# A change to a kernel

A Trainium2 kernel in Tile. Each change is traced through the code before it is run; then its result is given, and at the end why.

## The inputs

From the reference program:

~~~python
D_MODEL = 1024
BATCH = 1
SEQ = 512
DEPTH = 2
DEC_BATCH = 8
DEC_SEQ = 1
PAST_LEN = 4096
PAGE_SIZE = 128
CHUNK = 128
CONV_K = 4
EPS = 1e-6
RET_H = 4
RET_DK = D_MODEL // 8
RET_DV = D_MODEL // 4
RET_QK = RET_H * RET_DK
RET_V = RET_H * RET_DV
ROPE_THETA = 10000.0
ML_H = 4
ML_DH = D_MODEL // 4
ML_W = ML_H * ML_DH
SSM_H = 16
SSM_P = D_MODEL // 16
SSM_W = SSM_H * SSM_P
SSM_G = 4
SSM_N = 128
SSM_CONV_DIM = SSM_W + 2 * SSM_G * SSM_N
MEM_LEN = 256
MEM_H = 4
MEM_DH = D_MODEL // MEM_H
D_FF = 4 * D_MODEL
N_RET = 2 * RET_QK + 2 * RET_V
N_ML = 3 * ML_W + 2 * ML_H
N_SSM = SSM_W + SSM_CONV_DIM + SSM_H
N_GATE = 3 * D_MODEL
N_IN = N_RET + N_ML + N_SSM + N_GATE
kernel_name = 'hybrid_retention_mlstm_ssd_decoder_step'
~~~

The reference program's inputs, by name, type and shape:

~~~text
x_prompt: float32 [1, 512, 1024]
x_sample: float32 [8, 1, 1024]
mem_prompt: float32 [1, 256, 1024]
state_ret: float32 [2, 8, 4, 128, 256]
state_mlstm_C: float32 [2, 8, 4, 256, 256]
state_mlstm_n: float32 [2, 8, 4, 256]
state_mlstm_m: float32 [2, 8, 4]
state_mlstm_conv: float32 [2, 8, 3, 1024]
state_ssm: float32 [2, 8, 16, 64, 128]
state_ssm_conv: float32 [2, 8, 3, 2048]
cache_mem_k: float32 [2, 8, 256, 4, 256]
cache_mem_v: float32 [2, 8, 256, 4, 256]
norm_mix_w: float32 [2, 1024]
w_in: float32 [2, 1024, 12312]
ret_norm_w: float32 [2, 1024]
ml_conv_w: float32 [2, 4, 1024]
ml_conv_b: float32 [2, 1024]
ml_wq: float32 [2, 4, 256, 256]
ml_wk: float32 [2, 4, 256, 256]
ml_gate_b: float32 [2, 8]
ml_norm_w: float32 [2, 1024]
ssm_conv_w: float32 [2, 4, 2048]
ssm_conv_b: float32 [2, 2048]
ssm_dt_bias: float32 [2, 16]
ssm_A_log: float32 [2, 16]
ssm_D: float32 [2, 16]
ssm_norm_w: float32 [2, 1024]
w_br_ret: float32 [2, 1024, 1024]
w_br_ml: float32 [2, 1024, 1024]
w_br_ssm: float32 [2, 1024, 1024]
w_out_mix: float32 [2, 1024, 1024]
norm_mem_w: float32 [2, 1024]
mem_wq: float32 [2, 1024, 1024]
mem_wk: float32 [2, 1024, 1024]
mem_wv: float32 [2, 1024, 1024]
mem_wo: float32 [2, 1024, 1024]
norm_mlp_w: float32 [2, 1024]
mlp_w1: float32 [2, 1024, 4096]
mlp_w2: float32 [2, 4096, 1024]
norm_f_w: float32 [1024]
~~~

## The kernel

This version passes the check below. Parts that the changes do not touch are left out, as marked.

~~~python
from contextlib import ExitStack
import numpy as np
import concourse.bass as bass
import concourse.tile as tile
from concourse import mybir
from concourse._compat import with_exitstack
F32 = mybir.dt.float32
F32R = mybir.dt.float32r
I32 = mybir.dt.int32
AF = mybir.ActivationFunctionType
ALU = mybir.AluOpType
D = 1024
L = 512
NB = 8
T = L + NB
HF = T // 2
NT = 8
DEPTH = 2
C = 128
NC = L // C
PAST = 4096
EPS = 1e-6
ML = 256
EXT = 3 + T + 4 * NB
# ... lines 25 to 90 left out
def tile_trunk(ctx: ExitStack, tc: tile.TileContext, I, O):
    nc = tc.nc
    V, A, PE, G = nc.vector, nc.scalar, nc.tensor, nc.gpsimd
    ld, st_ = nc.sync, nc.sync
    const = ctx.enter_context(tc.tile_pool(name="const", bufs=1))
    wp = ctx.enter_context(tc.tile_pool(name="wp", bufs=1))
    act = ctx.enter_context(tc.tile_pool(name="act", bufs=1))
    un = ctx.enter_context(tc.tile_pool(name="un", bufs=1))
    sm = ctx.enter_context(tc.tile_pool(name="sm", bufs=1))
    psp = ctx.enter_context(tc.tile_pool(name="psp", bufs=2, space=bass.MemoryType.PSUM))
    psa = ctx.enter_context(tc.tile_pool(name="psa", bufs=4, space=bass.MemoryType.PSUM))
    dram = ctx.enter_context(tc.tile_pool(name="dram", bufs=1, space=bass.MemoryType.DRAM))
# ... lines 103 to 109 left out
    class Stream:
        def __init__(self, label, gen, delay=0.0):
            self.label, self.gen, self.done = label, gen, False
            self.ready = clk[0] + delay
            streams.append(self)
        def step(self):
            was, ph[0] = ph[0], self.label
            try:
                self.ready = clk[0] + next(self.gen)
            except StopIteration:
                self.done = True
                streams.remove(self)
            ph[0] = was
# ... lines 123 to 133 left out
    def mm(out, lhsT, rhs, start, stop):
        PE.matmul(out, lhsT=lhsT, rhs=rhs, start=start, stop=stop)
        n = 1
        for d in rhs.shape[1:]:
            n *= d
        clk[0] += (n / 2400.0 if rhs.dtype == F32R else max(n, 16) / 600.0) + 0.003
    def tr(out, in_, identity):
        PE.transpose(out=out, in_=in_, identity=identity)
        clk[0] += 0.06
    def soon():
        return tc.high_priority(offset=EOFF)
    def tl(pool, shape, tag, bufs=None, dt=F32):
        return pool.tile(shape, dt, tag=tag, name=nm(tag), bufs=bufs)
    def pa(shape=(128, 512)):
        return psa.tile(list(shape), F32, tag="pa", name=nm("pa"))
    ctx.enter_context(tc.manual_schedule(engines={mybir.EngineType.PE}))
    ident = const.tile([128, 128], F32, name="ident")
    ld.dma_start(out=ident, in_=I["ident"])
    rcol = const.tile([128, 16], F32, name="rcol")
    ld.dma_start(out=rcol, in_=I["rcol"])
    ones = const.tile([128, 128], F32, name="ones")
    V.memset(ones, 1.0)
# ... lines 156 to 179 stand in the diff
    def pieces(pairs):
        r = []
        for t in pairs:
            for k in range(2):
                r.append((t[:, 0, k, :], t[:, 1, k, :]))
# ... lines 185 to 218 left out
    def mmacc(ps, wl, xl, k0=0, k1=None, half=None):
# ... lines 220 to 230 left out
        ps = psp.tile([128, 2, 512], F32, tag="pp", name=nm("pp"))
# ... lines 232 to 236 left out
        A.activation(out=hi, in_=src, func=AF.Copy)
        V.tensor_tensor(out=lo, in0=src, in1=hi.bitcast(F32), op=ALU.subtract)
# ... lines 239 to 256 left out
    def rms_cols(srcs, ccol, eps):
        ps = pa()
        w = onesc[:, ccol:ccol + 1]
        for c in range(4):
            for i, s in enumerate(srcs):
                mm(ps[:, c:c + 1], lhsT=s[:, c * C:(c + 1) * C], rhs=w, start=(i == 0), stop=(i == len(srcs) - 1))
        for i, s in enumerate(srcs):
            mm(ps[:, 4:4 + NB], lhsT=w.to_broadcast([128, 128]), rhs=s[:, L:T], start=(i == 0), stop=(i == len(srcs) - 1))
        v = tl(sm, [128, 4 + NB], "rmsv", 2)
        V.tensor_scalar(out=v, in0=ps[:, 0:4 + NB], scalar1=eps, scalar2=None, op0=ALU.add)
        return rsqrt(v, 4 + NB)
    def diag_cols(r):
        dg = tl(un, [128, 4, 128], "E", 2)
        V.tensor_tensor(out=dg, in0=ident.unsqueeze(1).to_broadcast([128, 4, 128]),
                        in1=r[:, 0:4].unsqueeze(2).to_broadcast([128, 4, 128]), op=ALU.mult)
        return dg, r[:, 4:4 + NB]
    def bcast_diag(dg):
        p1 = pa()
        mm(p1, lhsT=ones, rhs=dg.rearrange("p a b -> p (a b)"), start=True, stop=True)
# ... lines 276 to 279 left out
        A.activation(out=rb[:, 0:L], in_=p1, func=AF.Copy)
        V.tensor_copy(out=rb[:, L:T], in_=d[1])
# ... lines 282 to 286 left out
        def tile(self, j):
            tag, n, o = (("ucp", 4, 0), ("pD", 2, 4), ("ktok", 2, 6))[0 if j < 4 else 1 if j < 6 else 2]
            if j == o:
                self.base[tag] = tl(un, [128, n, T], tag, 1)
            self.t[j] = self.base[tag][:, j - o, :]
            return self.t[j]
    class SumSq:
        def __init__(self):
            self.acc = None
        def add(self, x):
            if self.acc is None:
                self.acc = tl(un, [128, T], "Sst", 1)
                A.activation(out=self.acc, in_=x, func=AF.Square)
            else:
                t = tl(un, [128, T], "yb", 2)
                A.activation(out=t, in_=x, func=AF.Square)
                V.tensor_tensor(out=self.acc, in0=self.acc, in1=t, op=ALU.add)
# ... lines 304 to 309 stand in the diff
            for q in range(2):
                stg = tl(un, [128, 2, T], "st" if 2 * i + q < 3 else "qw", 3 if 2 * i + q < 3 else 1).rearrange("p a b -> p (a b)")[:, 0:512]
                with tc.high_priority(offset=WOFF):
                    ld.dma_start(out=stg, in_=I["memT"][:, 4 * i + 2 * q:4 * i + 2 * q + 2, :].rearrange("p a b -> p (a b)"))
                split(stg.rearrange("p (a b) -> p a b", a=2), mp[i][:, 0, 2 * q:2 * q + 2, :], mp[i][:, 1, 2 * q:2 * q + 2, :])
# ... lines 315 to 333 left out
        ps = psp.tile([128, 2, 512], F32, tag="pp", name=nm("pp"))
# ... lines 335 to 344 left out
    def layer(l, mp, load_x):
        nonlocal cols
        cols = tl(const, [128, NCOL], "cols", 2)
        ld.dma_start(out=cols, in_=I["cols"][l])
        acol = tl(const, [128, 1], "acol", 2)
        A.activation(out=acol[64:80], in_=cols[64:80, COLO["spec"] + 1:COLO["spec"] + 2], func=AF.Exp)
        V.tensor_scalar(out=acol[64:80], in0=acol[64:80], scalar1=-1.0, scalar2=None, op0=ALU.mult)
        nwr = tl(const, [128, 16], "nwr", 2)
        V.tensor_scalar(out=nwr[:, 0:8], in0=cols_of("retn"), scalar1=0.5, scalar2=None, op0=ALU.mult)
        V.tensor_scalar(out=nwr[:, 8:16], in0=cols_of("mln"), scalar1=0.5, scalar2=None, op0=ALU.mult)
        dhalf = tl(const, [128, 8], "dhalf", 2)
        V.tensor_scalar(out=dhalf, in0=cols_of("dexp"), scalar1=0.5, scalar2=None, op0=ALU.mult)
# ... lines 357 to 377 left out
        ps = proj(l, ("spec",), hx)
# ... lines 379 to 384 left out
        A.activation(out=e, in_=z, func=AF.Abs)
        A.activation(out=e, in_=e, func=AF.Exp, scale=-1.0)
        V.tensor_scalar(out=w_, in0=e, scalar1=1.0, scalar2=None, op0=ALU.add)
        A.activation(out=sp, in_=w_, func=AF.Ln)
        V.scalar_tensor_tensor(out=w_, in0=w_, scalar=-1.0, in1=e, op0=ALU.add, op1=ALU.subtract)
        V.scalar_tensor_tensor(out=sp, in0=z, scalar=0.0, in1=sp, op0=ALU.max, op1=ALU.add)
        V.tensor_tensor(out=sp, in0=sp, in1=w_, op=ALU.subtract)
# ... lines 392 to 394 left out
        cum = R2[64:80, 0, :]
        dt = sp[64:80, :]
        RT1 = R3[:, 0, :]
        RT2 = R3[:, 1, :]
        mm_ = R4[0:4, 0, :]
# ... lines 400 to 406 left out
        ld.dma_start(out=m0, in_=I["s_mlm"][l])
        colT = tl(un, [128, NC, 4, 16], "colT", 1)
        colD = tl(un, [128, NC, 2, 16], "colD", 1)
        scm = tl(sm, [128, 4, 32], "scm", 1)
        scs = tl(sm, [128, 2, 8, 8], "scs", 1)
        scd = tl(sm, [128, 4, 16], "scd", 1)
        def g_rows():
# ... lines 414 to 420 left out
            a = RT1[0:4, 0:L]
            V.tensor_tensor(out=a, in0=z[0:4, 0:L], in1=bb[:, 0:L], op=ALU.subtract)
            V.memset(mst, 0.0)
            for c in range(NC):
                s = slice(c * C, (c + 1) * C)
                V.tensor_tensor_scan(out=mm_[:, s], data0=ones[0:4, :], data1=a[:, s], initial=mst[:, c:c + 1], op0=ALU.mult, op1=ALU.max)
                e1 = (c + 1) * C
                V.tensor_tensor(out=mst[:, c + 1:c + 2], in0=mm_[:, e1 - 1:e1], in1=bb[:, e1 - 1:e1], op=ALU.add)
# ... lines 429 to 445 stand in the diff
            for c in range(NC):
                s = slice(c * C, (c + 1) * C)
                A.activation(out=ew[:, s], in_=cum[:, s], func=AF.Exp, scale=-1.0, bias=cend[:, c:c + 1])
            V.scalar_tensor_tensor(out=RT2[32:48, 0:L], in0=ew[:, 0:L], scalar=0.5, in1=dt[:, 0:L], op0=ALU.mult, op1=ALU.mult)
            A.activation(out=sms[:, 0:8], in_=dta[:, L:T], func=AF.Exp)
            V.tensor_scalar(out=sms[:, 8:16], in0=dt[:, L:T], scalar1=0.5, scalar2=None, op0=ALU.mult)
            A.activation(out=sms[:, 16:20], in_=cend, func=AF.Exp)
# ... lines 453 to 461 left out
            st_.dma_start(out=O["mlm_p"][l], in_=mst[:, NC:NC + 1])
            dgf = tl(un, [128, 256], "junk", 1)
            G.memset(dgf[:, 0:128], 0.0)
            dgm = dgf[0:4, 0:128].rearrange("p (a b) -> p a b", a=4)
            V.tensor_tensor(out=dgm, in0=smm.unsqueeze(1).to_broadcast([4, 4, 32]),
                            in1=ident[0:4, 0:4].unsqueeze(2).to_broadcast([4, 4, 32]), op=ALU.mult)
            yield 11.21
            ct = pa([128, NC, 128])
# ... lines 470 to 475 stand in the diff
            V.tensor_copy(out=colD, in_=ct[:, :, 0:64].rearrange("p c (q r) -> p c q r", q=2)[:, :, :, 0:16])
            pb = pa()
            mm(pb[:, 0:128], lhsT=ones, rhs=dgf[:, 0:128], start=True, stop=True)
            V.tensor_copy(out=scm.rearrange("p a b -> p (a b)"), in_=pb[:, 0:128])
            yield 9.01
            dsf = tl(un, [128, 256], "junk", 1)
            G.memset(dsf[:, 0:192], 0.0)
# ... lines 483 to 494 left out
            mm(pb[:, 0:64], lhsT=ones, rhs=dsf[:, 128:192], start=True, stop=True)
            V.tensor_copy(out=scd.rearrange("p a b -> p (a b)"), in_=pb[:, 0:64])
        s_rows = Stream("sp.", g_rows(), 10.78)
        cst = tl(un, [128, 24, 27], "cst", 1)
        ld.dma_start(out=cst.rearrange("p a b -> p (a b)"), in_=I["s_conv"][l])
        rr = [0]
        def new_rows(slot=None):
            if slot is None:
# ... lines 503 to 508 stand in the diff
            return t, t[:, 0:n * NB].rearrange("p (a b) -> p a b", a=n)
        def tok_rows(parts, scale=None, slot=None):
            n = len(parts)
            ps = pa()
            for i, p in enumerate(parts):
                tr(out=ps[:, i * 128:(i + 1) * 128], in_=p, identity=ident)
            r = new_rows(slot)
            w = n * 128
            s = 1.0 if scale is None else scale
            A.activation(out=r[0:NB, 0:w], in_=ps[0:NB, 0:w], func=AF.Copy, scale=s)
# ... lines 519 to 530 stand in the diff
        cs = tl(un, [128, 2080], "ucp", 1)
        ld.dma_start(out=cs[:, 0:2 * T + 512], in_=I["rtab"])
        cosT, sinT = cs[:, 0:T], cs[:, T:2 * T]
        retE = cs[:, 2 * T:2 * T + 512].rearrange("p (h t) -> p h t", h=4)
        ysr = tl(sm, [128, 2, 4, NB], "ys", 2)
        sgs = tl(sm, [128, 2, 4, NB], "sgs", 2)
        def rope(out, ps, scale):
# ... lines 538 to 560 left out
        def proj_R(h):
            ph[0] = "Rp."
            v = tl(un, [128, 2, EXT], "pB", 1)
            for i in range(2):
                ps = proj(l, ("in", OFF_V + 256 * h + 128 * i), hx)
                with soon():
                    A.activation(out=h2(v[:, i, 0:T]), in_=ps, func=AF.Copy)
            qk = tl(un, [128, 2, EXT], "pA", 1)
            ps = proj(l, ("in", OFF_K + 128 * h), hx)
            rope(qk[:, 1, 0:T], ps, float(np.float32(128.0 ** -0.5)))
            ps = proj(l, ("in", OFF_Q + 128 * h), hx)
            rope(qk[:, 0, 0:T], ps, None)
            sg = tl(un, [128, 2, T], "pC", 2)
            for i in range(2):
# ... lines 575 to 584 stand in the diff
                ps = pa([128, 2, 256])
                for cc in range(2):
                    for i in range(2):
                        c = 2 * c2 + cc
                        tr(out=ps[:, cc, i * 128:(i + 1) * 128], in_=src[:, i, c * C:(c + 1) * C], identity=ident)
                evac(c2, ps)
        def g_int_R(h, v, qk, sg, yps):
            q, k = qk[:, 0, :], qk[:, 1, :]
# ... lines 593 to 609 left out
            S = None
            for c in range(NC):
# ... lines 612 to 623 left out
                S = S2
# ... lines 625 to 636 left out
        def normalise(h, ysb, mv, rs, gt, kind, yps):
            nb = tl(sm, [128, NC], "nb", 2)
# ... lines 639 to 651 left out
            for i in range(2):
# ... lines 653 to 655 left out
                yb = keep[:, i, :] if stash else tl(un, [128, T], "yb", 2)
# ... lines 657 to 663 left out
                if not stash:
                    to_pair(yp, i, yb[:, 0:L])
            if stash:
                yield from unstash(keep, "br0", h, yps, slice(0, L))
        def unstash(keep, flag, h, yps, sl):
            while not flags[flag]:
                yield 0.5
            yps[h] = pair("y")
# ... lines 672 to 705 stand in the diff
            for i in range(2):
                mm(ps[:, 0:32], lhsT=ones, rhs=ys[:, i, :, :].rearrange("p a b -> p (a b)"), start=(i == 0), stop=(i == 1))
            yf = ys.rearrange("p i a b -> p i (a b)")
            V.scalar_tensor_tensor(out=yf, in0=ps[:, 0:32].unsqueeze(1).to_broadcast([128, 2, 32]), scalar=-1.0 / 256, in1=yf, op0=ALU.mult, op1=ALU.add)
# ... lines 710 to 769 left out
        def conv(ps, ti, wname, wi_, bname, out):
# ... lines 771 to 780 left out
            A.activation(out=c, in_=ext[:, 0:CV], func=AF.Identity, scale=col(wname, 4 * wi_), bias=col(bname, wi_))
# ... lines 782 to 784 left out
            A.activation(out=th, in_=c, func=AF.Tanh, scale=0.5)
            V.scalar_tensor_tensor(out=out, in0=th, scalar=1.0, in1=c, op0=ALU.add, op1=ALU.mult)
        def smp_cols(t):
# ... lines 788 to 797 stand in the diff
            ucp = tl(un, [128, 2, 2, T], "ucp", 1, F32R)
            for i in range(2):
# ... lines 800 to 802 left out
                split(c2[:, 0:L], ucp[:, 0, i, 0:L], ucp[:, 1, i, 0:L])
                s8 = smp_cols(c2)
                V.tensor_copy(out=ucp[:, 0, i, L:T], in_=s8)
# ... lines 806 to 822 left out
            for w in range(2):
                for i in range(2):
# ... lines 825 to 827 left out
                    for j in range(2):
                        ps = pa()
                        mmacc(ps, [(hi[:, s], lo[:, s]) for s in sl], xl, half=j)
                        with soon():
                            if j == 0:
                                A.activation(out=o[:, j, :], in_=ps[:, :HF], func=AF.Copy, scale=f)
                            else:
                                V.tensor_scalar(out=o[:, j, :], in0=ps[:, :HF], scalar1=f, scalar2=None, op0=ALU.mult)
            G.tensor_copy(out=qms[:, h, :, :], in_=q[:, :, L:T])
# ... lines 837 to 854 stand in the diff
                for kk in range(2):
                    mm(sc_[:, c, :], lhsT=k[:, kk, c * C:(c + 1) * C], rhs=q[:, kk, c * C:(c + 1) * C], start=(kk == 0), stop=(kk == 1))
            V.tensor_tensor(out=E, in0=sc_, in1=E, op=ALU.mult)
            qw = tl(un, [128, 2, 384], "qw", 1)
            for kk in range(2):
                V.tensor_tensor(out=qw[:, kk, :], in0=q[:, kk, 128:512], in1=wbs[:, 0:384], op=ALU.mult)
# ... lines 861 to 875 left out
            S = None
            for c in range(NC):
# ... lines 878 to 891 left out
                S = S2
# ... lines 893 to 902 left out
            V.tensor_tensor(out=den, in0=den, in1=colT[:, :, 2, h], op=ALU.max)
# ... lines 904 to 908 left out
            V.tensor_scalar(out=vv, in0=vv, scalar1=EPS, scalar2=None, op0=ALU.add)
            rs = rsqrt(vv, NC)
# ... lines 911 to 919 stand in the diff
            def load(bq):
                S = tl(un, [128, 2, 2, 256], "st", 3)
                ld.dma_start(out=S.rearrange("p a b c -> p (a b c)"), in_=I["s_ml"][l, h, bq])
                for bi in range(2):
                    A.activation(out=S[:, bi, :, :], in_=S[:, bi, :, :], func=AF.Copy, scale=scm[:, h, 2 * bq + bi:2 * bq + bi + 1])
# ... lines 925 to 941 stand in the diff
                    load(bq + 2)
        def g_end_M(ints, smps, yps):
            n = tl(sm, [128, 4, 2, NB], "nml", 1)
            ld.dma_start(out=n.rearrange("p a b c -> p (a b c)"), in_=I["s_mln"][l])
            t = tl(sm, [128, 4, 2, NB], "nmt", 1)
            for h in range(4):
                V.tensor_tensor(out=n[:, h], in0=n[:, h], in1=scm[:, h, 0:8].unsqueeze(1).to_broadcast([128, 2, NB]), op=ALU.mult)
# ... lines 949 to 962 left out
            while not all(s.done for s in smps):
                yield 0.5
            V.tensor_tensor(out=ysm.rearrange("p i a b -> p i (a b)"), in0=ysm.rearrange("p i a b -> p i (a b)"),
                            in1=den.rearrange("p a b -> p (a b)").unsqueeze(1).to_broadcast([128, 2, 32]), op=ALU.mult)
            yield 6.66
            yield from smp_norm(ysm, EPS)
            while not all(s.done for s in ints):
# ... lines 970 to 976 stand in the diff
                ps = proj(l, ("in", OFF_Z + 256 * g + 128 * i), hx)
# ... lines 978 to 991 stand in the diff
            X = tl(un, [128, 2, EXT], "pA", 1)
            for i in range(2):
                ps = proj(l, ("in", OFF_X + 256 * g + 128 * i), hx)
                conv(ps, 8 + 2 * g + i, "scw", 2 * g + i, "scb", X[:, i, 0:CV])
            BC = tl(un, [128, 2, EXT], "pB", 1)
            ps = proj(l, ("in", OFF_B + 128 * g), hx)
            conv(ps, 16 + g, "scw", 8 + g, "scb", BC[:, 0, 0:CV])
# ... lines 999 to 1014 stand in the diff
                    c = 2 * c2 + cc
                    for i in range(2):
                        tr(out=ps[:, cc, 2 * i:2 * i + 2, :].rearrange("p a b -> p (a b)"), in_=X[:, i, c * C:(c + 1) * C], identity=ident)
                cs_ = slice(2 * c2, 2 * c2 + 2)
                V.tensor_tensor(out=xdt[:, cs_], in0=ps, in1=colD[:, cs_, 0, 4 * g:4 * g + 4].unsqueeze(3).to_broadcast([128, 2, 4, 64]), op=ALU.mult)
                V.tensor_tensor(out=xw[:, cs_], in0=ps, in1=colD[:, cs_, 1, 4 * g:4 * g + 4].unsqueeze(3).to_broadcast([128, 2, 4, 64]), op=ALU.mult)
# ... lines 1021 to 1024 left out
            for c in range(NC):
                tr(out=ps[:, c, :], in_=Bf[:, c * C:(c + 1) * C], identity=ident)
            btok = tl(un, [128, NC, 128], "vtok", 1)
            A.activation(out=btok, in_=ps, func=AF.Copy, scale=0.5)
            ps = pa([128, NC, 128])
# ... lines 1030 to 1046 stand in the diff
            yield 10.59
            Ss = []
            for c in range(NC):
                u = pa()
                mm(u[:, 0:256], lhsT=btok[:, c, :], rhs=xw[:, c].rearrange("p a b -> p (a b)"), start=True, stop=True)
# ... lines 1052 to 1056 left out
                else:
                    V.tensor_tensor(out=S2, in0=Ss[-1], in1=scd[:, c, 4 * g:4 * g + 4].unsqueeze(2).to_broadcast([128, 4, 64]), op=ALU.mult)
                    V.tensor_tensor(out=S2.rearrange("p a b -> p (a b)"), in0=S2.rearrange("p a b -> p (a b)"), in1=u[:, 0:256], op=ALU.add)
                Ss.append(S2)
                yield 1.31
            st_.dma_start(out=O["ssm_p"][l, g], in_=Ss[3].rearrange("p a b -> p (a b)"))
            emask(1)
            yield 0.2
# ... lines 1065 to 1070 stand in the diff
                    for c in range(NC):
                        mm(yt[64 * rr_:64 * rr_ + 64, c, :], lhsT=xdt[:, c, r, :], rhs=E[:, c, :], start=True, stop=True)
                    if r + 2 < 4:
# ... lines 1074 to 1083 stand in the diff
                       start=True, stop=True)
                V.scalar_tensor_tensor(out=ebs[:, 0:384], in0=yi.rearrange("p a b -> p (a b)"), scalar=0.5, in1=ebs[:, 0:384], op0=ALU.mult, op1=ALU.mult)
                yv = yz[:, i, 0:L]
                V.tensor_tensor(out=yv[:, 128:512], in0=yv[:, 128:512], in1=ebs[:, 0:384], op=ALU.add)
                V.tensor_tensor(out=yv, in0=yv, in1=sz[:, i, 0:L], op=ALU.mult)
                yield 0.6
            while not s_smp.done:
                yield 0.5
            for i in range(2):
                j = 2 * g + i
                V.scalar_tensor_tensor(out=yss[:, j, :], in0=xs[:, i, :], scalar=dhalf[:, j:j + 1], in1=yss[:, j, :], op0=ALU.mult, op1=ALU.add)
                V.tensor_tensor(out=yz[:, i, L:T], in0=yss[:, j, :], in1=sz[:, i, L:T], op=ALU.mult)
            sqs = []
            for i in range(2):
# ... lines 1098 to 1105 stand in the diff
                while held[0] == 2:
                    yield 0.5
                held[0] += 1
# ... lines 1109 to 1113 left out
            for i in range(2):
                j = 2 * g + i
                yb = keep[:, i, :] if stash else tl(un, [128, T], "yb", 2)
                V.scalar_tensor_tensor(out=yb[:, 0:L], in0=yz[:, i, 0:L], scalar=col("ssmn", j), in1=p1, op0=ALU.mult, op1=ALU.mult)
                V.scalar_tensor_tensor(out=yb[:, L:T], in0=yz[:, i, L:T], scalar=col("ssmn", j), in1=p2, op0=ALU.mult, op1=ALU.mult)
                if not stash:
                    to_pair(yp, i, yb, slice(0, T))
# ... lines 1121 to 1127 stand in the diff
            for i in range(2):
                S = tl(un, [128, NB, 128], "st", 3)
                ld.dma_start(out=S.rearrange("p a b -> p (a b)"), in_=I["s_ssm"][l, 2 * g + i])
# ... lines 1131 to 1156 stand in the diff
            q, k, v, og = proj_M(h)
            mints.append(Stream("Mi.", g_int_M(h, q, k, v, og, yM), 0.29))
            msmps.append(Stream("Ms.", g_smp_M(h), 5.43))
            branch(0, BR0[h], yR, ints + smps + ends)
        ends = [Stream("Me.", g_end_M(list(mints), list(msmps), yM))]
        sints, ths = [], {}
        for g in range(4):
            X, BC, sz, xs, bcs = proj_S(g)
# ... lines 1165 to 1177 left out
        st_.dma_start(out=O["conv"][l], in_=cst.rearrange("p a b -> p (a b)"))
# ... lines 1179 to 1221 left out
        def g_mv():
            for k in range(8):
                if k % 2 == 0:
                    stg = tl(un, [128, 520], "row", 2)
# ... lines 1226 to 1315 left out
        def g_att_s(par):
# ... lines 1317 to 1319 left out
            bufs, depth = (3, 3) if par == 0 else (1, 2)
# ... lines 1321 to 1329 left out
            for hi_, h in enumerate(heads):
# ... lines 1331 to 1342 left out
                for part in range(2):
                    for bq in range(4):
                        n = hi_ * 8 + part * 4 + bq
                        t = tiles.pop(n)
                        bc = pa([128, 2, 256])
# ... lines 1348 to 1376 left out
        for kind, h in QV:
# ... lines 1378 to 1424 left out
        for g in range(9):
            if g < 8:
# ... lines 1427 to 1429 left out
                for i in range(4):
# ... lines 1431 to 1436 left out
                    for ps in pend:
                        ii = i if ps is pend[-1] else 0
                        rt = tl(un, [128, EXT], "cc", 2)[:, 0:T]
# ... lines 1440 to 1458 left out
    def first_x():
        xs0 = XTiles()
        ssq = SumSq()
        for j in range(NT):
            with tc.high_priority(offset=WOFF):
                ld.dma_start(out=xs0.tile(j), in_=I["xT"][:, j, :])
# ... lines 1465 to 1475 left out
        V.scalar_tensor_tensor(out=y, in0=xt[j], scalar=col("normf", j), in1=rb, op0=ALU.mult, op1=ALU.mult)
        st_.dma_start(out=O["yT"][:, j, :], in_=y)
# ... lines 1478 to 1525 left out
    return wall
def tables():
    f32 = np.float32
# ... lines 1529 to 1535 stand in the diff
    ang = (pos[None, :] * fr[:, None]).astype(f32)
    cos, sin = np.cos(ang).astype(f32), np.sin(ang).astype(f32)
    lg = np.log1p(-np.exp2(-5.0 - np.arange(4)))
    E = np.zeros((128, 4, 128), f32)
    idx = np.arange(128)
    for h in range(4):
        E[:, h, :] = np.where(t >= s, np.exp(-lg[h] * (s + 1.0)), 0.0)
# ... lines 1543 to 1550 left out
    r["rcol"] = rc
    sp = np.zeros((128, 136), f32)
    for k in range(16):
# ... lines 1554 to 1565 stand in the diff
    a = tables()
    a["wall"] = pack_weights(n)
    a["xT"] = feat(np.concatenate([n["x_prompt"][0], n["x_sample"][:, 0]], 0))
    a["memT"] = feat(n["mem_prompt"][0])
    cols = np.zeros((DEPTH, 128, NCOL), np.float32)
    def vec(v):
        return v.reshape(-1, 128).T
# ... lines 1573 to 1605 left out
def unpack(g):
# ... lines 1607 to 1622 left out
    mln_s = np.asarray(g["mln_s"]).reshape(DEPTH, 128, 4, 2, 8).transpose(0, 4, 2, 3, 1).reshape(DEPTH, 8, 4, 256)
    mlm_s = np.asarray(g["mlm_s"]).transpose(0, 2, 1)
    return tuple(c(t) for t in (
        y[:L].reshape(1, L, D), y[L:].reshape(NB, 1, D), ret_p, mlC_p, mln_p, mlm_p, cp[..., :1024], ssm_p, cp[..., 1024:], memk, memv,
        ret_s, mlC_s, mln_s, mlm_s, cs[..., :1024], ssm_s, cs[..., 1024:]))
def kernel(**inputs):
    import concourse.bacc as _bacc
# ... lines 1630 to 1636 stand in the diff
    with _tile.TileContext(nc) as tc:
        tile_trunk(tc, I, O)
# ... lines 1639 to 1641 left out
~~~

## The check

Each version is built for the chip and then run in the instruction-level simulator with its race detector on. The run must end, and the outputs must be finite and agree with the reference within bounds. A version can fail by a data race, a semaphore race, a deadlock, NaN or inf, wrong values, a read of memory that it has not written, or a refusal by the build. The simulator fills memory that was never written with NaN and refuses most reads of bytes that still belong to an earlier tile. Tile gives a tile its slot at its first write; tiles of one tag take their slots in the order in which the code first writes them, while other ready work may be reordered; a deadlock over slots is found when the kernel is built.

## Change 1, to the kernel above

~~~diff
--- before.py
+++ after.py
@@ -156,24 +156,18 @@
     onesc = const.tile([128, 2], F32, name="onesc")
     V.memset(onesc[:, 0:1], 1.0 / 1024.0)
     V.memset(onesc[:, 1:2], 1.0 / 256.0)
-    mstage = tl(un, [128, 520], "row", 2)
-    ld.dma_start(out=mstage[:, :128], in_=I["mask"])
-    maskr = const.tile([128, 128], F32R, name="maskr")
-    V.tensor_copy(out=maskr, in_=mstage[:, :128])
-    idr = const.tile([128, 128], F32R, name="idr")
-    V.tensor_copy(out=idr, in_=ident)
-    sel = const.tile([128, 2, 32], F32R, name="sel")
+    mask = const.tile([128, 128], F32, name="mask")
+    ld.dma_start(out=mask, in_=I["mask"])
+    sel = const.tile([128, 32], F32R, name="sel")
     V.memset(sel.bitcast(F32), 0.0)
-    for b0 in (0, 32, 64, 96):
-        V.tensor_copy(out=sel[b0:b0 + 32, b0 // 64, :], in_=ident[b0:b0 + 32, b0:b0 + 32])
+    for b0 in (0, 32):
+        V.tensor_copy(out=sel[b0:b0 + 32, :], in_=ident[b0:b0 + 32, b0:b0 + 32])
     spar = const.tile([128, 136], F32, name="spar")
     ld.dma_start(out=spar, in_=I["spar"])
     pmask = spar[:, 128:136]
     rows_r = [const.tile([128, 512], F32R, name=f"rows_r{i}") for i in range(2)]
     for t in rows_r:
         V.memset(t.bitcast(F32), 0.0)
-    RW = const.tile([128, 512], F32R, name="RW")
-    V.memset(RW.bitcast(F32), 0.0)
     def pair(tag):
         t = tl(act, [128, 2, 2, T], tag, 4, F32R)
         return t
@@ -304,6 +298,12 @@
     xscr = dram.tile([128, NT, T], F32, name="xscr")
     mscr = dram.tile([128, NT, T], F32, name="mscr")
     kscr = dram.tile([DEPTH, 128, 8 * ML], F32, name="kscr")
+    rscr = dram.tile([DEPTH, 20, L], F32, name="rscr")
+    sscr = dram.tile([DEPTH, 3, 4, NB * 512], F32, name="sscr")
+    def row_bcast(l, r, c0=0):
+        t = tl(un, [128, 512], "bcE", 2)
+        ld.dma_start(out=t[:, c0:L], in_=rscr[l, r, c0:L].partition_broadcast(128))
+        return t
     def mem_load():
         mp = [tl(act, [128, 2, 4, ML], "y", 4, F32R) for _ in range(2)]
         for i in range(2):
@@ -429,17 +429,15 @@
             V.tensor_scalar(out=nme, in0=mm_[:, 0:L].rearrange("p (c s) -> p c s", c=NC)[:, :, C - 1], scalar1=-1.0, scalar2=None, op0=ALU.mult)
             V.tensor_tensor(out=mt[:, 0:L], in0=mm_[:, 0:L], in1=bb[:, 0:L], op=ALU.add)
             A.activation(out=RT1[64:68, 0:L], in_=mt[:, 0:L], func=AF.Exp, scale=-1.0)
-            V.tensor_scalar(out=RW[0:4, :], in0=mm_[:, 0:L], scalar1=-1.0, scalar2=None, op0=ALU.mult)
-            V.scalar_tensor_tensor(out=RW[32:36, :], in0=mm_[:, 0:L], scalar=-1.0, in1=RW[0:4, :].bitcast(F32), op0=ALU.mult, op1=ALU.subtract)
+            st_.dma_start(out=rscr[l, 16:20, :], in_=mm_[:, 0:L])
             for c in range(NC):
                 s = slice(c * C, (c + 1) * C)
                 A.activation(out=RT1[32:36, s], in_=a[:, s], func=AF.Exp, bias=nme[:, c:c + 1])
             V.tensor_copy(out=smm[:, 28:32], in_=mst[:, 0:NC])
             V.tensor_tensor(out=smm[:, 24:28], in0=mst[:, 0:NC], in1=nme, op=ALU.add)
             A.activation(out=smm[:, 24:28], in_=smm[:, 24:28], func=AF.Exp)
-            V.tensor_scalar(out=RT1[96:112, 0:L], in0=cum[:, 0:L], scalar1=-1.0, scalar2=None, op0=ALU.mult)
-            V.tensor_copy(out=RW[64:80, :], in_=cum[:, 0:L])
-            V.tensor_tensor(out=RW[96:112, :], in0=cum[:, 0:L], in1=RW[64:80, :].bitcast(F32), op=ALU.subtract)
+            V.tensor_copy(out=RT1[96:112, 0:L], in_=cum[:, 0:L])
+            st_.dma_start(out=rscr[l, 0:16, :], in_=cum[:, 0:L])
             V.tensor_scalar(out=RT2[0:16, 0:L], in0=dt[:, 0:L], scalar1=0.5, scalar2=None, op0=ALU.mult)
             cend = tl(sm, [128, NC], "cend", 1)[64:80]
             V.tensor_copy(out=cend, in_=cum[:, 0:L].rearrange("p (c s) -> p c s", c=NC)[:, :, C - 1])
@@ -470,6 +468,7 @@
             for c in range(NC):
                 tr(out=ct[:, c, :], in_=RT1[:, c * C:(c + 1) * C], identity=ident)
             V.tensor_copy(out=colT, in_=ct.rearrange("p c (q r) -> p c q r", q=4)[:, :, :, 0:16])
+            V.tensor_scalar(out=colT[:, :, 0, 0:4], in0=colT[:, :, 0, 0:4], scalar1=-1.0, scalar2=None, op0=ALU.mult)
             ct = pa([128, NC, 128])
             for c in range(NC):
                 tr(out=ct[:, c, :], in_=RT2[:, c * C:(c + 1) * C], identity=ident)
@@ -503,6 +502,11 @@
                 slot = rr[0] % 2
                 rr[0] += 1
             return rows_r[slot]
+        def bn_tile(n, h, tag, bufs):
+            w = h * NB * n
+            t = tl(sm, [128, w - NB * n + C], tag, bufs)
+            G.memset(t[:, w:], 0.0)
+            return t, t[:, 0:w].rearrange("p (h b n) -> p h n b", h=h, n=n)
         def smp_tile(n, tag, bufs):
             t = tl(sm, [128, (n - 1) * NB + C], tag, bufs)
             G.memset(t[:, n * NB:], 0.0)
@@ -519,12 +523,22 @@
             V.scalar_tensor_tensor(out=r[32:32 + NB, 0:w], in0=ps[0:NB, 0:w], scalar=s, in1=r[0:NB, 0:w].bitcast(F32),
                                    op0=ALU.mult, op1=ALU.subtract)
             return r
+        def smp_scr(kind, h, src, n, scale=1.0):
+            ps = pa()
+            tr(out=ps[:, 0:128], in_=src, identity=ident)
+            rt = tl(sm, [128, 128], "rowt", 2)
+            A.activation(out=rt[0:NB * n, :], in_=ps[0:NB * n, 0:128], func=AF.Copy, scale=scale)
+            st_.dma_start(out=sscr[l, kind, h, 0:NB * n * 128].rearrange("(r f) -> r f", f=128), in_=rt[0:NB * n, :])
+        def smp_bcast(kind, h, b0, nb, w):
+            t = tl(un, [128, nb, w], "bc", 3)
+            ld.dma_start(out=t.rearrange("p a b -> p (a b)"), in_=sscr[l, kind, h, b0 * w:(b0 + nb) * w].partition_broadcast(128))
+            return t
         def dot(out, x, y):
             j = tl(un, [128, 256], "junk", 1)
             n = x.shape[-1]
             V.tensor_tensor_reduce(out=j[:, 0:n], in0=x, in1=y, scale=1.0, scalar=0.0, op0=ALU.mult, op1=ALU.add, accum_out=out)
-        def sel_b(b, up=0):
-            return sel[:, up, b:b + 1].to_broadcast([128, 128])
+        def sel_b(b):
+            return sel[:, b:b + 1].to_broadcast([128, 128])
         def to_pair(pt, k, f32t, s=None):
             s = slice(0, L) if s is None else s
             split(f32t, pt[:, 0, k, s], pt[:, 1, k, s])
@@ -575,10 +589,11 @@
                 ps = proj(l, ("in", OFF_G + 256 * h + 128 * i), hx)
                 swish_tile(sg[:, i, :], ps)
             G.tensor_copy(out=sgs[:, :, h, :], in_=sg[:, :, L:T])
-            s8w, s8 = smp_tile(4, "vqk8", 4)
-            G.tensor_copy(out=s8[:, 0:2, :], in_=v[:, :, L:T])
-            G.tensor_copy(out=s8[:, 2:4, :], in_=qk[:, :, L:T])
-            return v, qk, sg, s8, [s8w[:, (2 + i) * NB:(2 + i) * NB + C] for i in range(2)]
+            v8 = tl(sm, [128, 2, NB], "v8", 4)
+            G.tensor_copy(out=v8, in_=v[:, :, L:T])
+            qkw, qk8 = bn_tile(2, 1, "qk8", 2)
+            G.tensor_copy(out=qk8[:, 0], in_=qk[:, :, L:T])
+            return v, qk, sg, v8, qkw
         LG = [float(np.log1p(-np.exp2(np.float32(-5.0 - i)))) for i in range(4)]
         def tok_major(dst, src, evac):
             for c2 in range(2):
@@ -672,34 +687,37 @@
             for i in range(2):
                 to_pair(yps[h], i, keep[:, i, sl], sl)
             held[0] -= 1
-        def g_smp_R(h, vs, qks):
-            while not s_rows.done or (h and not smps[h - 1].done):
+        def g_smp_R(h, vs, qkw):
+            while not s_rows.done:
+                yield 0.5
+            smp_scr(0, h, qkw, 2)
+            while h and not smps[h - 1].done:
                 yield 0.5
             Ss = []
             g = float(np.exp(np.float32(LG[h])))
-            r = tok_rows(qks)
             for hb in range(2):
                 S = tl(un, [128, 4, 2, 128], "st", 3)
                 Sf = S.rearrange("p a b c -> p (a b c)")
                 ld.dma_start(out=Sf, in_=I["s_ret"][l, h, hb])
                 A.activation(out=Sf, in_=Sf, func=AF.Copy, scale=g)
                 Ss.append((S, Sf))
-            yield 3.69
+            bcs = [smp_bcast(0, h, 2 * q, 2, 256) for q in range(2)]
+            yield 7.0
             for hb in range(2):
                 S, Sf = Ss[hb]
-                for b2 in range(2):
-                    bc = pa([128, 2, 256])
-                    for bi in range(2):
-                        b = hb * 4 + b2 * 2 + bi
-                        mm(bc[:, bi, :], lhsT=sel_b(b), rhs=r[:, 0:256], start=True, stop=True)
-                    for bi in range(2):
-                        bl = b2 * 2 + bi
-                        b = hb * 4 + bl
-                        for i in range(2):
-                            V.scalar_tensor_tensor(out=S[:, bl, i, :], in0=bc[:, bi, 128:256], scalar=vs[:, i, b:b + 1],
-                                                   in1=S[:, bl, i, :], op0=ALU.mult, op1=ALU.add)
-                            dot(ysr[:, i, h, b:b + 1], S[:, bl, i, :], bc[:, bi, 0:128])
-                    yield 4.09
+                for bl in range(4):
+                    b = hb * 4 + bl
+                    if bl % 2 == 0:
+                        bt = bcs.pop(0)
+                        if b < 4:
+                            bcs.append(smp_bcast(0, h, b + 4, 2, 256))
+                    bc = bt[:, bl % 2:]
+                    for i in range(2):
+                        V.scalar_tensor_tensor(out=S[:, bl, i, :], in0=bc[:, 0, 128:256], scalar=vs[:, i, b:b + 1],
+                                               in1=S[:, bl, i, :], op0=ALU.mult, op1=ALU.add)
+                        dot(ysr[:, i, h, b:b + 1], S[:, bl, i, :], bc[:, 0, 0:128])
+                    if bl % 2:
+                        yield 4.09
                 st_.dma_start(out=O["ret_s"][l, h, hb], in_=Sf)
         def smp_norm(ys, eps):
             ps = pa()
@@ -788,10 +806,8 @@
             return t[:, SW0:SW0 + 4 * (NB - 1) + 1:4]
         ysm = tl(sm, [128, 2, 4, NB], "ys", 2)
         ogs = tl(sm, [128, 2, 4, NB], "sgs", 2)
-        qmw, qms = smp_tile(8, "qms", 1)
-        kmw, kms = smp_tile(8, "kms", 1)
-        qms = qms.rearrange("p (h i) b -> p h i b", i=2)
-        kms = kms.rearrange("p (h i) b -> p h i b", i=2)
+        qkmw, qkm = bn_tile(4, 4, "qkm", 1)
+        qms, kms = qkm[:, :, 0:2, :], qkm[:, :, 2:4, :]
         vms = tl(sm, [128, 4, 2, NB], "vms", 1)
         def proj_M(h):
             ph[0] = "Mp."
@@ -837,18 +853,17 @@
             G.tensor_copy(out=kms[:, h, :, :], in_=k[:, :, L:T])
             return q, k, v, og
         def g_int_M(h, q, k, v, og, yps):
-            ps = pa([128, NC, 128])
-            mm(ps.rearrange("p a b -> p (a b)"), lhsT=sel_b(h), rhs=RW, start=True, stop=False)
-            mm(ps, lhsT=idr, rhs=maskr.unsqueeze(1).to_broadcast([128, NC, 128]), start=False, stop=True)
+            mb = row_bcast(l, 16 + h)
+            yield 2.5
             E = tl(un, [128, NC, 128], "E", 2)
             for c in range(NC):
-                A.activation(out=E[:, c, :], in_=ps[:, c, :], func=AF.Exp, bias=colT[:, c, 0, h:h + 1])
-            wb = pa()
-            mm(wb[:, 0:384], lhsT=sel_b(h), rhs=RW[:, 128:512], start=True, stop=True)
+                A.activation(out=E[:, c, :], in_=mb[:, c * C:(c + 1) * C], func=AF.Relu, bias=colT[:, c, 0, h:h + 1])
+            A.activation(out=E, in_=E, func=AF.Exp, scale=-1.0)
+            G.affine_select(out=E, in_=E, pattern=[[0, NC], [1, C]], compare_op=ALU.is_ge, fill=0.0, base=0, channel_multiplier=-1)
             wbs = tl(un, [128, T], "yb", 2)
             for c in range(1, NC):
-                s = slice((c - 1) * C, c * C)
-                A.activation(out=wbs[:, s], in_=wb[:, s], func=AF.Exp, bias=scm[:, h, 28 + c:29 + c])
+                s = slice(c * C, (c + 1) * C)
+                A.activation(out=wbs[:, (c - 1) * C:c * C], in_=mb[:, s], func=AF.Exp, scale=-1.0, bias=scm[:, h, 28 + c:29 + c])
             yield 0.58
             sc_ = pa([128, NC, 128])
             for c in range(NC):
@@ -911,9 +926,9 @@
             V.tensor_tensor(out=rs, in0=rs, in1=rd, op=ALU.mult)
             yield from normalise(h, ysb, mv, rs, og, "M", yps)
         def g_smp_M(h):
+            smp_scr(1, h, qkmw[:, h * 32:h * 32 + C], 4)
             while h and not msmps[h - 1].done:
                 yield 0.5
-            r = tok_rows([t[:, (2 * h + i) * NB:(2 * h + i) * NB + C] for t in (qmw, kmw) for i in range(2)])
             vs = tl(sm, [128, 2, NB], "vs", 2)
             V.tensor_tensor(out=vs, in0=vms[:, h], in1=scm[:, h, 8:16].unsqueeze(1).to_broadcast([128, 2, NB]), op=ALU.mult)
             Ss = {}
@@ -925,17 +940,19 @@
                 Ss[bq] = S
             load(0)
             load(1)
-            yield 2.3
+            bcs = [smp_bcast(1, h, b, 1, 512) for b in range(2)]
+            yield 7.0
             for bq in range(4):
                 S = Ss.pop(bq)
                 for bi in range(2):
                     b = 2 * bq + bi
-                    bc = pa()
-                    mm(bc, lhsT=sel_b(b), rhs=r, start=True, stop=True)
+                    bc = bcs.pop(0)
+                    if b < 6:
+                        bcs.append(smp_bcast(1, h, b + 2, 1, 512))
                     for i in range(2):
-                        V.scalar_tensor_tensor(out=S[:, bi, i, :], in0=bc[:, 256:512], scalar=vs[:, i, b:b + 1], in1=S[:, bi, i, :],
+                        V.scalar_tensor_tensor(out=S[:, bi, i, :], in0=bc[:, 0, 256:512], scalar=vs[:, i, b:b + 1], in1=S[:, bi, i, :],
                                                op0=ALU.mult, op1=ALU.add)
-                        dot(ysm[:, i, h, b:b + 1], S[:, bi, i, :], bc[:, 0:256])
+                        dot(ysm[:, i, h, b:b + 1], S[:, bi, i, :], bc[:, 0, 0:256])
                     yield 1.84
                 st_.dma_start(out=O["mlC_s"][l, h, bq], in_=S.rearrange("p a b c -> p (a b c)"))
                 if bq + 2 < 4:
@@ -970,7 +987,6 @@
                 yield 0.5
             smp_finish(ysm, ogs, 8, yps)
         yss = tl(sm, [128, 8, NB], "yss", 1)
-        selp = [None]
         def proj_Z(g, sz):
             ph[0] = "Sp."
             for i in range(2):
@@ -978,14 +994,6 @@
                 swish_tile(sz[:, i, :], ps)
         def proj_S(g):
             ph[0] = "Sp."
-            if selp[0] is None:
-                sp_ = tl(un, [128, 2080], "ucp", 1, F32R)
-                G.memset(sp_[0:64, 0:1024].bitcast(F32), 0.0)
-                for q in range(2):
-                    stg = tl(un, [128, 520], "row", 2)
-                    ld.dma_start(out=stg[64:128, 0:512], in_=I["selp"][:, q * 512:(q + 1) * 512])
-                    V.tensor_copy(out=sp_[64:128, q * 512:(q + 1) * 512], in_=stg[64:128, 0:512])
-                selp[0] = sp_
             sz = tl(un, [128, 2, T], "pC", 2)
             if g < 3:
                 proj_Z(g, sz)
@@ -999,16 +1007,17 @@
             ps = proj(l, ("in", OFF_C + 128 * g), hx)
             conv(ps, 20 + g, "scw", 12 + g, "scb", BC[:, 1, 0:CV])
             xs = tl(sm, [128, 2, NB], "xs8", 2)
-            bcw, bcs = smp_tile(2, "bc8", 2)
+            bcw, bcs = bn_tile(2, 1, "bc8", 2)
             for i in range(2):
                 G.tensor_copy(out=xs[:, i, :], in_=smp_cols(X[:, i, :]))
-                G.tensor_copy(out=bcs[:, i, :], in_=smp_cols(BC[:, i, :]))
-            return X, BC, sz, xs, [bcw[:, i * NB:i * NB + C] for i in range(2)]
+                G.tensor_copy(out=bcs[:, 0, i, :], in_=smp_cols(BC[:, i, :]))
+            return X, BC, sz, xs, bcw
         def g_int_S(g, X, BC, sz, xs, s_smp, yps):
             Bf, Cf = BC[:, 0, :], BC[:, 1, :]
             xdt = tl(un, [128, NC, 4, 64], "ktok", 1)
             xw = tl(un, [128, NC, 4, 64], "ysb", 1)
             yz = tl(un, [128, 2, T], "pD", 1)
+            eps = {r: row_bcast(l, 4 * g + r) for r in range(2)}
             for c2 in range(2):
                 ps = pa([128, 2, 4, 64])
                 for cc in range(2):
@@ -1030,17 +1039,18 @@
             for c in range(NC):
                 mm(ps[:, c, :], lhsT=Bf[:, c * C:(c + 1) * C], rhs=Cf[:, c * C:(c + 1) * C], start=True, stop=True)
             cbs = tl(un, [128, NC, 128], "qw", 1)
-            A.activation(out=cbs, in_=ps, func=AF.Copy, scale=0.25)
+            V.scalar_tensor_tensor(out=cbs, in0=ps, scalar=0.25, in1=mask.unsqueeze(1).to_broadcast([128, NC, 128]), op0=ALU.mult, op1=ALU.mult)
             yield 2.73
             Es = {}
             def emask(r):
-                ep = pa([128, NC, 128])
+                ep = eps.pop(r)
+                if r + 2 < 4:
+                    eps[r + 2] = row_bcast(l, 4 * g + r + 2)
                 hd = 4 * g + r
-                mm(ep.rearrange("p a b -> p (a b)"), lhsT=sel_b(hd, 1), rhs=RW, start=True, stop=False)
-                mm(ep, lhsT=idr, rhs=maskr.unsqueeze(1).to_broadcast([128, NC, 128]), start=False, stop=True)
                 E = tl(un, [128, NC, 128], "E", 2)
                 for c in range(NC):
-                    A.activation(out=E[:, c, :], in_=ep[:, c, :], func=AF.Exp, bias=colT[:, c, 3, hd:hd + 1])
+                    A.activation(out=E[:, c, :], in_=ep[:, c * C:(c + 1) * C], func=AF.Relu, scale=-1.0, bias=colT[:, c, 3, hd:hd + 1])
+                A.activation(out=E, in_=E, func=AF.Exp, scale=-1.0)
                 V.tensor_tensor(out=E, in0=E, in1=cbs, op=ALU.mult)
                 Es[r] = E
             emask(0)
@@ -1065,6 +1075,9 @@
             for i in range(2):
                 j = 2 * g + i
                 yt = pa([128, NC, 128])
+                ebs = tl(un, [128, T], "yb", 2)
+                for q in range(2):
+                    ld.dma_start(out=ebs[64 * q:64 * q + 64, 0:384], in_=rscr[l, 2 * j + q, 128:512].partition_broadcast(64))
                 for rr_ in range(2):
                     r = 2 * i + rr_
                     E = Es.pop(r)
@@ -1074,10 +1087,7 @@
                         emask(r + 2)
                     yield 3.09
                 V.tensor_tensor(out=yz[:, i, 0:L], in0=yz[:, i, 0:L], in1=yt.rearrange("p a b -> p (a b)"), op=ALU.add)
-                eb = pa()
-                mm(eb[:, 0:384], lhsT=selp[0][:, j * 128:(j + 1) * 128], rhs=RW[:, 128:512], start=True, stop=True)
-                ebs = tl(un, [128, T], "yb", 2)
-                A.activation(out=ebs[:, 0:384], in_=eb[:, 0:384], func=AF.Exp)
+                A.activation(out=ebs[:, 0:384], in_=ebs[:, 0:384], func=AF.Exp)
                 yi = pa([128, 3, 128])
                 for c in range(1, NC):
                     mm(yi[:, c - 1, :], lhsT=Ss[c - 1][:, 2 * i:2 * i + 2, :].rearrange("p a b -> p (a b)"), rhs=Cf[:, c * C:(c + 1) * C],
@@ -1098,8 +1108,9 @@
                 sq = tl(un, [128, T], "yb", 2)
                 A.activation(out=sq, in_=yz[:, i, :], func=AF.Square)
                 sqs.append(sq)
-            yield 7.3
-            d = diag_cols(rms_cols(sqs, 1, 4 * EPS))
+            G.tensor_tensor(out=sqs[0], in0=sqs[0], in1=sqs[1], op=ALU.add)
+            yield 8.3
+            d = diag_cols(rms_cols(sqs[:1], 1, 4 * EPS))
             yield 11.46
             stash = not flags["br1"]
             if stash:
@@ -1121,7 +1132,7 @@
             if stash:
                 yield from unstash(keep, "br1", g, yps, slice(0, T))
         def g_smp_S(g, xs, bcs):
-            r = tok_rows(bcs, 0.5)
+            smp_scr(2, g, bcs, 2, 0.5)
             xd = tl(sm, [128, 2, NB], "xd8", 2)
             V.tensor_tensor(out=xd, in0=xs, in1=scs[:, 1, 2 * g:2 * g + 2, :], op=ALU.mult)
             Sp = []
@@ -1131,26 +1142,28 @@
                 for b in range(NB):
                     A.activation(out=S[:, b, :], in_=S[:, b, :], func=AF.Copy, scale=scs[:, 0, 2 * g + i, b:b + 1])
                 Sp.append(S)
-            yield 6.67
+            bcq = [smp_bcast(2, g, 2 * q, 2, 256) for q in range(2)]
+            yield 8.0
             for b2 in range(4):
-                bc = pa([128, 2, 256])
-                for bi in range(2):
-                    mm(bc[:, bi, :], lhsT=sel_b(2 * b2 + bi), rhs=r[:, 0:256], start=True, stop=True)
+                bt = bcq.pop(0)
+                if b2 < 2:
+                    bcq.append(smp_bcast(2, g, 2 * b2 + 4, 2, 256))
                 for bi in range(2):
                     b = 2 * b2 + bi
+                    bc = bt[:, bi]
                     for i in range(2):
                         S = Sp[i]
-                        V.scalar_tensor_tensor(out=S[:, b, :], in0=bc[:, bi, 0:128], scalar=xd[:, i, b:b + 1], in1=S[:, b, :], op0=ALU.mult, op1=ALU.add)
-                        dot(yss[:, 2 * g + i, b:b + 1], S[:, b, :], bc[:, bi, 128:256])
+                        V.scalar_tensor_tensor(out=S[:, b, :], in0=bc[:, 0:128], scalar=xd[:, i, b:b + 1], in1=S[:, b, :], op0=ALU.mult, op1=ALU.add)
+                        dot(yss[:, 2 * g + i, b:b + 1], S[:, b, :], bc[:, 128:256])
                 yield 7.45
             for i in range(2):
                 st_.dma_start(out=O["ssm_s"][l, 2 * g + i], in_=Sp[i].rearrange("p a b -> p (a b)"))
         yR, yM, yS = {}, {}, {}
         ints, smps = [], []
         for h in range(4):
-            v, qk, sg, s8, qks = proj_R(h)
+            v, qk, sg, v8, qkw = proj_R(h)
             ints.append(Stream("Ri.", g_int_R(h, v, qk, sg, yR), 2.6))
-            smps.append(Stream("Rs.", g_smp_R(h, s8[:, 0:2], qks), 2.66))
+            smps.append(Stream("Rs.", g_smp_R(h, v8, qkw), 2.66))
         ends = [Stream("Re.", g_end_R(list(ints), list(smps), yR))]
         mints, msmps = [], []
         for h in range(4):
@@ -1529,7 +1542,7 @@
     r = {}
     r["ident"] = np.eye(128, dtype=f32)
     s, t = np.meshgrid(np.arange(128), np.arange(128), indexing="ij")
-    r["mask"] = np.where(t >= s, 0.0, -1e30).astype(f32)
+    r["mask"] = (t >= s).astype(f32)
     half = 64
     fr = np.power(f32(10000.0), -np.arange(half, dtype=f32) / f32(half)).astype(f32)
     pos = np.concatenate([np.arange(L), np.full(NB, PAST)]).astype(f32)
@@ -1554,12 +1567,6 @@
         sp[64 + k, (k % 2) * 64:(k % 2) * 64 + 64] = 1.0
         sp[64 + k, 128 + k // 2] = 1.0
     r["spar"] = sp
-    se = np.zeros((64, 8, 128), f32)
-    for j in range(8):
-        for q in range(2):
-            se[2 * j + q, j, q * 64:(q + 1) * 64] = 1.0
-            se[32 + 2 * j + q, j, q * 64:(q + 1) * 64] = 1.0
-    r["selp"] = se.reshape(64, 1024)
     return r
 def pack(inp):
     n = {k: np.asarray(v) for k, v in inp.items()}
@@ -1630,7 +1637,7 @@
     import concourse.tile as _tile
     from concourse.bass_utils import run_bass_kernel_spmd as _run
     arrays = pack(inputs)
-    nc = _bacc.Bacc("TRN2", target_bir_lowering=False, num_devices=1, dynamic_dma_scratch_size=4096)
+    nc = _bacc.Bacc("TRN2", target_bir_lowering=False, num_devices=1, dynamic_dma_scratch_size=1024)
     I = {k: nc.dram_tensor(k, a.shape, mybir.dt.from_np(a.dtype), kind="ExternalInput").ap() for k, a in arrays.items()}
     O = {"o_" + k: None for k in OUTS}
     O = {k: nc.dram_tensor("o_" + k, s, F32, kind="ExternalOutput").ap() for k, s in OUTS.items()}
~~~

### Trace

1. Hunks in order.
- Constants: `maskr`, `idr`, `RW` go; `mask` is a 0/1 F32 tile; `sel` shrinks to [128, 32].
- DRAM scratch `rscr` [2, 20, 512] and `sscr` [2, 3, 4, 4096]; `row_bcast` uses the new tag "bcE", 2 slots.
- `g_rows`: `mm_` goes to `rscr[l, 16:20]`, `cum` to `rscr[l, 0:16]`; `RT1[96:112]` holds +cum; `colT[:, :, 0, 0:4]` is negated.
- New `bn_tile`, `smp_scr` (tag "rowt"), `smp_bcast` (tag "bc", 3 slots).
- `proj_R`: "v8" (4 slots), "qk8" (2 slots). `g_smp_R`, `g_smp_M`, `g_smp_S` broadcast through DRAM.
- `qkm` replaces `qms`/`kms`.
- `g_int_M`: Relu, Exp, `affine_select`. `g_int_S`: prefetch `eps`, masked `cbs`, `ebs` by DMA, GpSimd add of `sqs`.
- `selp` removed; DMA scratch 4096 to 1024.

2. Is the SSD decay unchanged? Old: exp(cum[t] − cum[s]) for t ≥ s. New: `Relu, scale=-1.0, bias=colT[:, c, 3, ...]` gives relu(cum[s] − cum[t]), with `colT` index 3 now +cum from `RT1[96:112]`. The Exp with scale −1 gives exp(cum[t] − cum[s]) when cum falls along t, which `acol` = −exp(...) and a softplus `dt` imply. For t < s the value is 1, and `mask` in `cbs` zeroes it. No overflow arises.

3. Is the mLSTM decay unchanged? Old: exp(a[s] − mm[t]). New: relu(mm[t] − a[s]) with the negated column, then exp(−·). `mm_` is a running max of `a`, so the argument is non-negative for t ≥ s. `pattern=[[0, NC], [1, C]]`, `channel_multiplier=-1` give t − s ≥ 0, fill 0. Both operands are `E` in SBUF, legal for GpSimd. `wbs` reads `mb[:, c*C:(c+1)*C]` for c = 1..3, columns 128..511, as `RW[:, 128:512]` did. Other readers of `colT[..., 0, ...]` would lie in left-out lines.

4. Do the sample layouts match? `bn_tile(2, 1, ...)`: w = 16, width 16 − 16 + 128 = 128, `memset(t[:, 16:])`, column = 2b + n. The transpose input is [128, 128], fully written by the copy and the memset. Row r = 2b + n lands at element 128r, so batch b covers b·256..b·256+255, q first and k second, which `bc[:, 0, 0:128]` and `128:256` expect. For `qkm`: w = 128, width 224, column = 32h + 4b + n; h = 3 reads 96:224, in bounds; 32 rows × 128 = 4096 fills the `sscr` row exactly.

5. Does `smp_scr(1, h, qkmw[:, h*32:h*32+C], 4)` read unwritten bytes? For h = 0 it reads columns 0:128, while columns 32:128 belong to heads 1..3, written by their `proj_M`. The old `tok_rows` read `qmw[:, 0:128]` with w = 64, where columns 16:64 also belonged to later heads, and there h = 0 had no wait either. Either those columns were written by then or the simulator tolerates that transpose; the deciding lines are left out. For h ≥ 1 the read moves ahead of `while h and not msmps[h - 1].done`. The stream is created after `proj_M(h)`, so the 32 rows that are kept are written. More of the window belongs to later heads than before, so this stays a possible read of unwritten memory.

6. Slots of "bc" (3) in `g_smp_R`: two loads, then at b = 0 pop tile 0 and load a third, at b = 2 pop tile 1 and load a fourth into tile 0's slot, whose readers (b = 0, 1) are already traced. The queue order is batches 0-1, 2-3, 4-5, 6-7, matching b. `g_smp_M`: at trip b tile b+2 takes the slot of tile b−1, already read; the last load at b = 5 fetches batch 7. `g_smp_S` follows the R pattern with `2*b2 + 4` = 4, 6. Within one stream the count closes. Overlap of the last R stream with the first M stream is not excluded by a printed line.

7. Slots of "bcE" (2) in `g_int_S`. `eps = {r: row_bcast(...) for r in range(2)}` writes tile A (r = 0) and B (r = 1), filling both slots. `emask(0)` pops A, then writes tile C (r = 2) before tracing A's four Relu reads. C needs A's release, so three tiles are live in trace order. A's reads depend on A's DMA, `colT` and an "E" slot, none on C. Tile may reorder ready work, so does C simply wait?

8. It does unless a fixed order links them. `tc.manual_schedule(engines={PE})` covers PE only; C's DMA is on the sync queue and A's reads are on ScalarE. Follow the chain: A's reads need an "E" slot. E(0) is first written by those reads, after earlier "E" tiles whose readers are already traced. So A releases, C loads. `emask(1)`: pops B, writes D (r = 3), which waits for B's reads into E(1), the second "E" slot; they need nothing from D. `emask(2)` reads C into E(2), needing E(0) released by the `yt` matmuls traced just before it. `emask(3)` likewise. No cycle forms inside one group.

9. Across streams: group g+1's A' and B' may be traced while group g has yet to write C or D. Writes of a tag keep code order. Suppose order C, A', B', D. A' takes B's slot only after B's reads in `emask(1)`, traced after D; those reads do not need D. B' then needs C released by `emask(2)`, and D needs A' released by `emask(0)` of g+1, whose `cbs` and `xdt` use single-slot tags. `xdt`, `xw`, `yz` are first written after the `eps` loads, so those tags do not hold A' back. A′'s Relu reads need only an "E" slot in tag order, where E(3) of group g, waiting on D, could precede it: a cycle. Whether S streams overlap like this is set in left-out lines 1165 to 1177; single-slot "pA" and "pB" suggest little overlap.

10. "qk8" has 2 slots: its reader `smp_scr(0, h, ...)` is a PE transpose traced only after `s_rows.done`. `proj_R(2)` writes the third tile by GpSimd memset and copy. If `s_rows` finished late, that write waits on a later PE instruction, but `g_int_R` reads `qk`, and "pA" (1 slot) needs the `G.tensor_copy` to finish before `proj_R(3)` writes it. The printed delay and yields of `s_rows` give 10.78 + 11.21 + 9.01 ≈ 31 µs, with lines left out between. One `proj_R` holds six projections; their time depends on left-out `proj`. A cycle is possible only if `s_rows` outlasts three heads.

11. Space: "bcE" adds 4096 B, "bc" 6144 B, "rowt" 1024 B, `mask` 512 B; `RW` (2048), `maskr`, `idr` (1024) and 128 B of `sel` go, and the scratch shrinks by 3072. The total cannot be formed. All new DMAs issue from `nc.sync`, so the smaller GpSimd descriptor scratch does not serve them. Remaining `sel_b` callers with `rows_r` use rows 0:8 and 32:40, which `b0 in (0, 32)` covers.

12. `ebs` is now first written before `emask` and the `yield 3.09` pauses, holding one of two "yb" slots longer; its DMA reads `rscr[l, 2j+q]`, rows up to 15, written in `g_rows`. `sqs[0] += sqs[1]` keeps the sum over 256 channels with weight 1/256.

13. The arithmetic and layouts agree, and Tile orders the DRAM tiles' stores and loads. No fault is certain from the printed lines. Possible ones, ranked: a slot cycle on "bcE", "qk8" or "yb"; lack of space; the `qkmw` read. The riskiest new access is the third "bcE" load in `emask`, closed because the Relu reads of `ep` do not depend on it. The forecast is a narrow pass.

Verdict before the run: it passes the check (chance of passing: 55 in 100).

### Result

The version passed the check. It also gave the right result on a Trainium2 chip.

## Why change 1 passed

A near version produced NaN or inf:

~~~text
NonfiniteError: dt.float32@Si.bcE_1516_10099_set:[[512, 128], [1, 128]]_acted has 222 nonfinite elements, 1.35498046875%
~~~

From that version to this one:

~~~diff
--- before.py
+++ after.py
@@ -437,5 +437,5 @@
             V.tensor_tensor(out=smm[:, 24:28], in0=mst[:, 0:NC], in1=nme, op=ALU.add)
             A.activation(out=smm[:, 24:28], in_=smm[:, 24:28], func=AF.Exp)
-            V.tensor_scalar(out=RT1[96:112, 0:L], in0=cum[:, 0:L], scalar1=-1.0, scalar2=None, op0=ALU.mult)
+            V.tensor_copy(out=RT1[96:112, 0:L], in_=cum[:, 0:L])
             st_.dma_start(out=rscr[l, 0:16, :], in_=cum[:, 0:L])
             V.tensor_scalar(out=RT2[0:16, 0:L], in0=dt[:, 0:L], scalar1=0.5, scalar2=None, op0=ALU.mult)
@@ -469,4 +469,5 @@
                 tr(out=ct[:, c, :], in_=RT1[:, c * C:(c + 1) * C], identity=ident)
             V.tensor_copy(out=colT, in_=ct.rearrange("p c (q r) -> p c q r", q=4)[:, :, :, 0:16])
+            V.tensor_scalar(out=colT[:, :, 0, 0:4], in0=colT[:, :, 0, 0:4], scalar1=-1.0, scalar2=None, op0=ALU.mult)
             ct = pa([128, NC, 128])
             for c in range(NC):
@@ -857,5 +858,6 @@
             E = tl(un, [128, NC, 128], "E", 2)
             for c in range(NC):
-                A.activation(out=E[:, c, :], in_=mb[:, c * C:(c + 1) * C], func=AF.Exp, scale=-1.0, bias=colT[:, c, 0, h:h + 1])
+                A.activation(out=E[:, c, :], in_=mb[:, c * C:(c + 1) * C], func=AF.Relu, bias=colT[:, c, 0, h:h + 1])
+            A.activation(out=E, in_=E, func=AF.Exp, scale=-1.0)
             G.affine_select(out=E, in_=E, pattern=[[0, NC], [1, C]], compare_op=ALU.is_ge, fill=0.0, base=0, channel_multiplier=-1)
             wbs = tl(un, [128, T], "yb", 2)
@@ -1048,6 +1050,7 @@
                 E = tl(un, [128, NC, 128], "E", 2)
                 for c in range(NC):
-                    A.activation(out=E[:, c, :], in_=ep[:, c * C:(c + 1) * C], func=AF.Exp, bias=colT[:, c, 3, hd:hd + 1])
-                V.scalar_tensor_tensor(out=E, in0=E, scalar=1.0, in1=cbs, op0=ALU.min, op1=ALU.mult)
+                    A.activation(out=E[:, c, :], in_=ep[:, c * C:(c + 1) * C], func=AF.Relu, scale=-1.0, bias=colT[:, c, 3, hd:hd + 1])
+                A.activation(out=E, in_=E, func=AF.Exp, scale=-1.0)
+                V.tensor_tensor(out=E, in0=E, in1=cbs, op=ALU.mult)
                 Es[r] = E
             emask(0)
~~~

The weakest place was the decay matrix in `emask`. The original kernel added `maskr` (−1e30 for t < s) in PSUM before the Exp, so masked entries came out as 0. The change removes that and applies a 0/1 `mask` afterwards, through `cbs`. The exponent for t < s must therefore be bounded some other way.

The near version ran `func=AF.Exp, bias=colT[:, c, 3, hd:hd + 1]` directly on `ep`, with −cum in `RT1[96:112]`. That is exp(cum[t] − cum[s]). `acol` is negative and `dt` is a softplus, so cum likely falls along t. The exponent is then positive for t < s and can overflow. The clamp `op0=ALU.min` came one instruction later.

The message names an activation on a "Si." `bcE` tile, one 128 × 128 chunk, with 222 nonfinite elements: 222 of 16384 is the printed 1.355%. The deciding rule comes from the message: inf in an activation's result fails, whatever follows.

This version runs `AF.Relu, scale=-1.0` with +cum as bias, then `AF.Exp, scale=-1.0`. The exponent is at most 0, `E` is at most 1, and `cbs` zeroes t < s. `g_int_M` gets the same form with the negated `colT[:, :, 0, 0:4]`; no message names it.

On a chip, `min` with 1.0 would likely have absorbed +inf (not run).

The trace in hindsight. Step 2 decided it: it followed the Relu and then the Exp, and concluded "No overflow arises". Step 3 did the same for `g_int_M`. Step 7 is true in "C needs A's release, so three tiles are live in trace order", and step 8 was right that this makes no cycle inside one group. Its "earlier "E" tiles whose readers are already traced" is not shown across streams: `diag_cols` writes an "E" tile, and `g_int_S` pauses at `yield 11.46` before using `d`. The counts in steps 4, 6 and 11 recompute. Steps 3, 5, 6, 9, 10 and 11 rested in part on left-out lines, and the fall of cum in step 2 was inferred. The pass settles the slot cycles on "bcE", "qk8", "yb" and "bc", the space, and the `qkmw` read. Step 13 named the third "bcE" load as riskiest; the near run shows the exponent was.

To carry over. When an additive −1e30 mask before an Exp is replaced by a 0/1 mask or a clamp after it, check the sign and size of the exponent on the masked entries, and that it is bounded before the Exp runs.
